# A change to a kernel

A Trainium2 kernel in raw Bass. Each change is traced through the code before it is run; then its result is given, and at the end why.

## The inputs

From the reference program:

~~~python
D_MODEL = 1024
BATCH = 1
SEQ = 1024
DEPTH = 1
DEC_BATCH = 8
DEC_SEQ = 8
PAST_LEN = 2048
PAGE_SIZE = 128
ATTN_HEADS = 8
HEAD_DIM = 64
ATTN_WIDTH = ATTN_HEADS * HEAD_DIM
N_KV_HEADS = 2
KV_GROUP = ATTN_HEADS // N_KV_HEADS
IDX_HEADS = 8
IDX_DIM = 64
INDEX_TOPK = 256
ROPE_THETA = 500000.0
Q_BLOCK = 128
CONV_CH = D_MODEL - ATTN_WIDTH
CONV_WIDTH = 31
D_FF = 4 * D_MODEL
RMS_EPS = 1e-6
LN_EPS = 1e-5
IN_SIZES = (ATTN_WIDTH, N_KV_HEADS * HEAD_DIM, N_KV_HEADS * HEAD_DIM,
            IDX_HEADS * IDX_DIM, IDX_DIM, IDX_HEADS, CONV_CH, CONV_CH)
D_IN = sum(IN_SIZES)
kernel_name = 'hymba_conformer_dsa_decoder_step'
_drawn_inputs = setup_inputs
def setup_inputs(seed: int = 0) -> dict:
    key = jax.random.key(seed)
    ks = jax.random.split(key, 24)
    n_pages = PAST_LEN // PAGE_SIZE
    n_used = DEC_BATCH * n_pages
    n_pool = n_used + n_used // 4
    nrm = jax.random.normal
    f32 = jnp.float32
    page_table = jax.random.permutation(ks[0], n_pool)[:n_used].reshape(DEC_BATCH, n_pages).astype(jnp.int32)
    return {
        'x_prompt': nrm(ks[1], (BATCH, SEQ, D_MODEL), f32),
        'x_sample': nrm(ks[2], (DEC_BATCH, DEC_SEQ, D_MODEL), f32),
        'cache_k': nrm(ks[3], (DEPTH, n_pool, PAGE_SIZE, N_KV_HEADS, HEAD_DIM), f32),
        'cache_v': nrm(ks[4], (DEPTH, n_pool, PAGE_SIZE, N_KV_HEADS, HEAD_DIM), f32),
        'cache_idx_k': nrm(ks[5], (DEPTH, n_pool, PAGE_SIZE, IDX_DIM), f32),
        'state_conv': 0.5 * nrm(ks[6], (DEPTH, DEC_BATCH, CONV_WIDTH - 1, CONV_CH), f32),
        'page_table': page_table,
        'norm_mix_pre': 1.0 + 0.05 * nrm(ks[7], (DEPTH, D_MODEL), f32),
        'w_in': nrm(ks[8], (DEPTH, D_MODEL, D_IN), f32) * D_MODEL ** -0.5,
        'conv_dw_w': nrm(ks[9], (DEPTH, CONV_WIDTH, CONV_CH), f32) * CONV_WIDTH ** -0.5,
        'conv_dw_b': 0.02 * nrm(ks[10], (DEPTH, CONV_CH), f32),
        'conv_ln_g': 1.0 + 0.05 * nrm(ks[11], (DEPTH, CONV_CH), f32),
        'conv_ln_b': 0.02 * nrm(ks[12], (DEPTH, CONV_CH), f32),
        'w_out': nrm(ks[13], (DEPTH, ATTN_WIDTH + CONV_CH, D_MODEL), f32) * (ATTN_WIDTH + CONV_CH) ** -0.5,
        'norm_mix_post': 1.0 + 0.05 * nrm(ks[14], (DEPTH, D_MODEL), f32),
        'norm_mlp_pre': 1.0 + 0.05 * nrm(ks[15], (DEPTH, D_MODEL), f32),
        'w_up': nrm(ks[16], (DEPTH, D_MODEL, D_FF), f32) * D_MODEL ** -0.5,
        'w_down': nrm(ks[17], (DEPTH, D_FF, D_MODEL), f32) * D_FF ** -0.5,
        'norm_mlp_post': 1.0 + 0.05 * nrm(ks[18], (DEPTH, D_MODEL), f32),
    }
def setup_inputs(seed=0):
    import zlib
    import numpy as np
    out = dict(_drawn_inputs(seed))
    spreads = {}
    factors = {'conv_ln_b': 3.777}
    for name, (base, spread) in spreads.items():
        noise = np.random.default_rng([zlib.crc32(name.encode()), seed]).standard_normal(out[name].shape)
        drawn = base * np.exp(spread * noise) if base else spread * noise
        out[name] = __import__('jax').numpy.asarray(drawn.astype(out[name].dtype))
    for name, factor in factors.items():
        out[name] = (out[name] * factor).astype(out[name].dtype)
    return out
~~~

## The kernel

This version passes the check below. Parts that the changes do not touch are left out, as marked.

~~~python
from contextlib import ExitStack
import numpy as np
import concourse.bass as bass
from concourse import mybir
F32 = mybir.dt.float32
BF16 = mybir.dt.bfloat16
U32 = mybir.dt.uint32
I32 = mybir.dt.int32
ALU = mybir.AluOpType
ACT = mybir.ActivationFunctionType
AX_X = mybir.AxisListType.X
P = 128
D = 1024
KC = D // P
SEQ = 1024
NB = 8
NT = 8
T = SEQ + NB * NT
RT = SEQ // P + 1
PAST = 2048
PAGE = 128
NPG = PAST // PAGE
RUN = PAST // P
KEYS = PAST + NT
HD = 64
NH = 8
NKV = 2
GRP = NH // NKV
TOPK = 256
CCH = 512
CC = CCH // P
CW = 31
# ... lines 33 to 40 left out
SCALE = HD ** -0.5
# ... lines 42 to 51 left out
SEL_BLOCKS = [i for i in range(SEQ // P) if P * (i + 1) > TOPK]
# ... lines 53 to 57 left out
SC_COLS = _o
MK_OFF = [P * (i * (i + 1) // 2) for i in range(SEQ // P)]
MK_COLS = P * (SEQ // P) * (SEQ // P + 1) // 2
# ... lines 61 to 67 stand in the diff
        ps = whole.enter_context(nc.psum_tensor("ps", [P, 8, 512], F32))
        bank = [ps[:, i, :] for i in range(8)]
        def sb_in(stack, name, shape, dt=F32):
            return stack.enter_context(nc.sbuf_tensor(name, shape, dt))
        def sem(name):
            return whole.enter_context(nc.semaphore(name))
        m = {}
        m["identf"] = sb_in(whole, "identf", [P, P])
        m["identb"] = sb_in(whole, "identb", [P, P], BF16)
        m["moT"] = sb_in(whole, "moT", [P, KC, T])
        m["gvec"] = sb_in(whole, "gvec", [P, 2 * KC + CC * 3])
# ... lines 79 to 82 left out
        with ExitStack() as qkv:
# ... lines 84 to 99 left out
            with ExitStack() as st:
# ... lines 101 to 103 left out
                with ExitStack() as s2:
                    phase_project(nc, s2, sem, sb_in, ps, bank, m, a, out)
                with ExitStack() as s2:
                    phase_select(nc, s2, sem, sb_in, ps, bank, m, a, out)
            with ExitStack() as st:
                phase_attend(nc, st, sem, sb_in, ps, bank, m, a, out)
        with ExitStack() as st:
            phase_out_mlp(nc, st, sem, sb_in, ps, bank, m, a, out)
def phase_project(nc, st, sem, sb_in, ps, bank, m, a, out):
    identf, hT, wring, gvec, neghalf = m["identf"], m["hT"], m["wring"], m["gvec"], m["neghalf"]
# ... lines 114 to 154 left out
    s_te = sem("p_te")
# ... lines 156 to 170 left out
    s_s = sem("p_s")
# ... lines 172 to 202 left out
    with nc.Block() as block:
        @block.sync
        def _(sp):
# ... lines 206 to 231 left out
        def _(pool):
# ... lines 233 to 296 left out
        def _(act):
            def sum_squares(i):
# ... lines 299 to 302 left out
                nc.scalar.activation(square[0:n, :], x[0:n, i % XB, :], ACT.Square,
                                     accum_out=ssq[0:n, i:i + 1]).then_inc(s_sq, 1)
            def normalise(i):
                n = rows_of(i)
                act.wait_ge(s_rs, i + 1)
                nc.scalar.activation(x[0:n, i % XB, :], x[0:n, i % XB, :], ACT.Copy,
                                     scale=rstd[0:n, i:i + 1]).then_inc(s_xn, 1)
# ... lines 310 to 351 left out
        def _(pe):
# ... lines 353 to 438 left out
        def _(dve):
# ... lines 440 to 449 left out
            def take_t(u):
# ... lines 451 to 455 left out
                if g == 0 and i == RT - 1:
                    dve.wait_ge(s_zero, 1)
                    for h2 in range(2):
                        for b2 in range(2):
                            rows = src[h2 * HD:(h2 + 1) * HD, :, :].rearrange("p c (r b t) -> p r c b t", b=2, t=NT)
# ... lines 461 to 471 left out
                elif g == 1:
                    nc.vector.tensor_copy(kiH[0:HD, cols], src[0:HD, 0, :])
                    nc.vector.tensor_copy(kiH[HD:P, cols], src[0:HD, 0, :])
                    if i == RT - 1:
                        rows = src[0:HD, 0, :].rearrange("p (r b t) -> p r b t", b=2, t=NT)
                        for b2 in range(2):
                            nc.vector.tensor_copy(kiN[b2 * HD:(b2 + 1) * HD, :, :], rows[:, :, b2, :])
                    last = nc.vector.tensor_copy(m["kT"][:, cols], src[:, 1, :])
# ... lines 480 to 501 left out
            for k, (i, h) in enumerate(steps):
# ... lines 503 to 506 left out
                if h == 0:
                    nc.vector.tensor_scalar(o, relus[:, k % 2, 0:n], w, None, ALU.mult).then_inc(s_acc, 1)
                else:
                    dve.wait_ge(s_acc, k)
                    nc.vector.scalar_tensor_tensor(out=o, in0=relus[:, k % 2, 0:n], scalar=w, in1=o,
                                                   op0=ALU.mult, op1=ALU.add).then_inc(s_acc, 1)
# ... lines 513 to 524 left out
def convolution(nc, m, s_cv):
    conv, u, dw, gvec = m["moT"][:, CC:KC, :], m["u"], m["dw"], m["gvec"]
    taps = [0]
    def convolve(dve, n):
        for k in range(taps[0], min(taps[0] + n, DVE_CC * CW)):
            c, j = divmod(k, CW)
            o, src = conv[:, c, 0:SEQ], u[:, c, j:j + SEQ]
            if j == 0:
                nc.vector.tensor_scalar(o, src, dw[:, c, 0:1], gvec[:, 2 * KC + c:2 * KC + c + 1],
                                        ALU.mult, ALU.add).then_inc(s_cv, 1)
            else:
                dve.wait_ge(s_cv, k)
                nc.vector.scalar_tensor_tensor(out=o, in0=src, scalar=dw[:, c, j:j + 1], in1=o,
                                               op0=ALU.mult, op1=ALU.add).then_inc(s_cv, 1)
            taps[0] = k + 1
    return convolve
def phase_select(nc, st, sem, sb_in, ps, bank, m, a, out):
    identf, hT, wring, gvec = m["identf"], m["hT"], m["wring"], m["gvec"]
    moT, mask, maskS, scoresS = m["moT"], m["mask"], m["maskS"], m["scoresS"]
    u, us = m["u"], m["us"]
    scores = moT[:, 0:CC, :].rearrange("p c t -> p (c t)")
    conv = moT[:, CC:KC, :]
    wq = sb_in(st, "wq", [P, KC, GRP_COLS[2]])
    SROWS = NB * NT
    QC = GRP_COLS[2]
# ... lines 550 to 555 stand in the diff
    cs = sb_in(st, "csq", [P, 2, RT, HALF])
    bits = sb_in(st, "bits", [P, 32], U32)
# ... lines 558 to 576 left out
    s_c = sem("s_c")
    s_w = [sem(f"s_w{i}") for i in range(3)]
    s_h = sem("s_h")
# ... lines 580 to 585 stand in the diff
    s_cand = sem("s_cand")
    s_keep = sem("s_keep")
    s_v = sem("s_v")
    s_next = sem("s_next")
    s_t = sem("s_t")
    s_tadd = sem("s_tadd")
    s_tr = sem("s_tr")
    s_te = sem("s_te")
# ... lines 594 to 602 left out
    s_un = sem("s_un")
# ... lines 604 to 622 left out
    HEV = 2
    with nc.Block() as block:
        @block.sync
        def _(sp):
# ... lines 627 to 638 left out
            sp.wait_ge(s_te, HEV + 1)
            sp.dma_start(out["conv_p"], tail[0:HIST, 0, :]).then_inc(s_ho, 16)
            sp.wait_ge(s_te, HEV + 2)
# ... lines 642 to 645 left out
        def _(pool):
# ... lines 647 to 649 left out
            pool.wait_ge(s_c, 16 * CONSTS)
# ... lines 651 to 663 left out
            last.then_inc(s_un, 1)
            for i in range(RT):
# ... lines 666 to 668 left out
                cos = cs[0:n, 0, i, :].unsqueeze(1).broadcast_to([n, NH, HALF])
                sin = cs[0:n, 1, i, :].unsqueeze(1).broadcast_to([n, NH, HALF])
# ... lines 671 to 674 left out
                nc.gpsimd.tensor_tensor(t[0], x1, cos, ALU.mult).then_inc(s_ro, 1)
                nc.gpsimd.tensor_tensor(t[1], x2, sin, ALU.mult).then_inc(s_ro, 1)
                nc.gpsimd.tensor_tensor(t[2], x2, cos, ALU.mult).then_inc(s_ro, 1)
                nc.gpsimd.tensor_tensor(t[3], x1, sin, ALU.mult).then_inc(s_ro, 1)
                pool.wait_ge(s_ro, 5 * i + 4)
# ... lines 680 to 685 stand in the diff
                act.wait_ge(s_tr, e + 1)
                hb = NB // HEV
                nc.scalar.copy(us[:, :, e * hb:(e + 1) * hb, 0:HIST],
                               bank[e].rearrange("p (c r) -> p c r", c=CC)[:, :, 0:hb * HIST].rearrange(
                                   "p c (b r) -> p c b r", b=hb)).then_inc(s_te, 1)
            def take_turn(i):
                n = rows_of(i)
                act.wait_ge(s_tq, i + 1)
                nc.scalar.activation(m["qT"][:, :, i * P:i * P + n],
                                     bank[i % 2].rearrange("p (c t) -> p c t", c=4)[:, :, 0:n], ACT.Copy,
                                     scale=SCALE).then_inc(s_tqe, 1)
            def take_q(i):
# ... lines 698 to 701 left out
                nc.scalar.copy(z[0:n, i % 3, :], bank[2 + i % 6][0:n, 0:QC]).then_inc(s_ze, 1)
            def take_u(q):
# ... lines 704 to 706 left out
                b0 = 2 + 2 * (q % 3)
# ... lines 708 to 715 left out
            for it in range(BITS):
                act.wait_ge(s_cand, it + 1)
                for j in ACT_SETS:
                    n, sc, mk = sets[j]
                    last = nc.scalar.activation(mk, sc, ACT.Sign, bias=cand[0:n, j:j + 1].bitcast(F32),
                                                accum_out=count[0:n, j:j + 1])
# ... lines 722 to 748 left out
        def _(pe):
# ... lines 750 to 809 left out
        def _(dve):
# ... lines 811 to 823 left out
            def count_all(which, against, op):
                for j in which:
                    n, sc, mk = sets[j]
                    last = nc.vector.tensor_scalar(mk, sc, against[0:n, j:j + 1].bitcast(F32), None, op, ALU.add,
                                                   accum_out=count[0:n, j:j + 1])
# ... lines 829 to 883 left out
            nc.vector.tensor_scalar(need[:], count[:], -1.0, float(TOPK), ALU.mult, ALU.add).then_inc(s_t, 1)
            dve.wait_ge(s_t, 1)
            dve.wait_ge(s_u, len(uunits))
            for q, j in enumerate(TIE_ORDER):
# ... lines 888 to 893 left out
                last.then_inc(s_t, 1)
                dve.wait_ge(s_t, 3 * q + 2)
                nc.vector.tensor_tensor_scan(order[0:n, 0:w], tie[q % 2][0:n, 0:w], tie[q % 2][0:n, 0:w], 0.0, ALU.add,
                                             ALU.max).then_inc(s_t, 1)
                dve.wait_ge(s_t, 3 * q + 3)
                nc.vector.scalar_tensor_tensor(out=tie[q % 2][0:n, 0:w], in0=order[0:n, 0:w], scalar=need[0:n, j:j + 1],
                                               in1=tie[q % 2][0:n, 0:w], op0=ALU.is_le, op1=ALU.mult).then_inc(s_t, 1)
                dve.wait_ge(s_t, 3 * q + 4)
                for s, dst, _ in tie_parts(j):
# ... lines 903 to 936 stand in the diff
    s_c = sem("a_c")
    s_vn = sem("a_vn")
# ... lines 939 to 941 left out
    s_vp = [sem(f"a_vp{i}") for i in range(2)]
    s_s = sem("a_s")
    s_m = sem("a_m")
    s_p = sem("a_p")
    s_t = sem("a_t")
# ... lines 947 to 955 stand in the diff
    s_sm = sem("a_sm")
    s_sp = sem("a_sp")
# ... lines 958 to 961 left out
    s_sa = sem("a_sa")
    s_sx = sem("a_sx")
# ... lines 964 to 970 stand in the diff
    s_var = sem("a_var")
    s_ve = sem("a_ve")
    s_rs = sem("a_rs")
    s_dg = sem("a_dg")
    s_bc = sem("a_bc")
    s_nm = sem("a_nm")
# ... lines 977 to 984 stand in the diff
    with nc.Block() as block:
        @block.sync
        def _(sp):
            sp.dma_start(ones[:], a["ones"]).then_inc(s_c, 16)
            for b in range(NB):
                sp.dma_start(vnew[:, b, :], v[b * NT:(b + 1) * NT, RT - 1, :]).then_inc(s_vn, 16)
        @block.gpsimd
        def _(pool):
            def load(cache, dst, b, s):
                pool.indirect_dma_start(out=dst, out_offset=None,
# ... lines 995 to 1005 stand in the diff
                r = rows_of(tiles[-1])
                if r < P:
                    nc.gpsimd.tensor_tensor(lnv[0:r, 1, tiles[-1]:tiles[-1] + 1], lnv[0:r, 0, tiles[-1]:tiles[-1] + 1],
                                            neghalf[0:r, :], ALU.pow)
                    tiles = tiles[:-1]
                cols = slice(tiles[0], tiles[-1] + 1)
                nc.gpsimd.tensor_tensor(lnv[:, 1, cols], lnv[:, 0, cols], neghalf[:].broadcast_to([P, len(tiles)]),
                                        ALU.pow).then_inc(s_rs, 1)
            def load_keys(pr):
# ... lines 1015 to 1044 stand in the diff
                    inverse_sigma(k - 1)
        @block.scalar
        def _(act):
# ... lines 1048 to 1085 stand in the diff
                if b >= 2 and q == 0:
                    act.wait_ge(s_ss, b // 2)
                nc.scalar.copy(kpT[:, b % 2, q * 512:(q + 1) * 512], bank[5 + e % 2]).then_inc(s_ke, 1)
            def squares(n):
# ... lines 1090 to 1093 left out
                nc.scalar.activation(sq[:, :, 0:w], conv[:, :, t0:t0 + w], ACT.Square).then_inc(s_sq, 1)
            def swish(n):
                t0, w = TCH[n]
                act.wait_ge(s_nm, n + 1)
                for c in range(CC):
# ... lines 1099 to 1101 left out
                    y = conv[:, c, t0:t0 + w]
                    g, b = gvec[:, 2 * KC + CC + c:2 * KC + CC + c + 1], gvec[:, 2 * KC + 2 * CC + c:2 * KC + 2 * CC + c + 1]
                    nc.scalar.activation(gate[:, q % CC, 0:w], y, ACT.Sigmoid, scale=g, bias=b)
                    nc.scalar.activation(y, y, ACT.Identity, scale=g, bias=b).then_inc(s_y, 1)
            def exponentials(k):
                act.wait_ge(s_sm, k + 1)
                if k >= 1:
# ... lines 1109 to 1114 stand in the diff
            for e in range(PT + 2):
                take_pages(e)
            exponentials(0)
# ... lines 1118 to 1127 left out
                if k >= 1:
                    swish(k - 1)
        @block.tensor
# ... lines 1131 to 1147 stand in the diff
                    for b in range(nb):
# ... lines 1149 to 1181 stand in the diff
                    pe.wait_ge(s_kp[b % 2], 16 * (b // 2 + 1))
                    if e >= 2:
                        pe.wait_ge(s_ke, e - 1)
                    if e % PT < 2 and pr >= 2:
                        pe.wait_ge(s_se, SP_TURNS * (pr - 1))
                    for j in range(4):
                        last = nc.tensor.transpose(bank[5 + e % 2][:, j * P:(j + 1) * P],
                                                   kpage[:, b % 2, (4 * q + j) * P:(4 * q + j + 1) * P],
                                                   identf[:])
# ... lines 1191 to 1205 left out
            def turn_probabilities(pr):
                pe.wait_ge(s_sp, pr + 1)
                pe.wait_ge(s_ke, PT * min(pr + 2, NPAIR))
                for q in range(SP_TURNS):
# ... lines 1210 to 1212 left out
                    for j in range(4 * q, min(4 * q + 4, NPG + 1)):
                        w = P if j < NPG else NT
                        last = nc.tensor.transpose(bank[5 + e % 2][0:w, (j % 4) * P:(j % 4 + 1) * P],
                                                   probS[:, j * P:j * P + w], identf[:])
                    last.then_inc(s_st, 1)
            def pair_values(pr):
                pe.wait_ge(s_se, SP_TURNS * (pr + 1))
                pe.wait_ge(s_vp[pr % 2], 16 * 2 * (pr // 2 + 1))
                if pr >= 1:
                    pe.wait_ge(s_cen, pr)
# ... lines 1223 to 1229 stand in the diff
                last.then_inc(s_so, 1)
            def channel_sums(n):
# ... lines 1232 to 1238 stand in the diff
                for c in range(CC):
                    last = nc.tensor.matmul(ln_wide[:, 0:w], ones[:], conv[:, c, t0:t0 + w],
                                            start=(c == 0), stop=(c == CC - 1))
                last.then_inc(s_sum, 1)
            def row_squares(n):
                pe.wait_ge(s_sq, n + 1)
                pe.wait_ge(s_sn, n + 2)
                for q, i in enumerate(ln_tiles[n]):
# ... lines 1247 to 1251 left out
            def spread_sigma(n):
                pe.wait_ge(s_dg, n + 1)
                for q, i in enumerate(ln_tiles[n]):
                    r = rows_of(i)
                    last = nc.tensor.matmul(ln_wide[:, q * P:q * P + r], ones[0:r, :], spread[0:r, q, 0:r],
# ... lines 1257 to 1263 stand in the diff
            for half in range(2):
                turn_pages(0, half)
            pair_scores(0)
            for half in range(2):
                turn_pages(1, half)
            for k in range(NPAIR):
# ... lines 1270 to 1280 left out
                nc.tensor.transpose(bank[7][:, P:2 * P], aoS[:, k % 2, :], identf[:]).then_inc(s_sa, 1)
# ... lines 1282 to 1284 left out
                    pe.wait_ge(s_sf, 2 * (k + 1))
                    spread_sigma(k - 1)
# ... lines 1287 to 1311 stand in the diff
                    if j >= 4:
                        dve.wait_ge(s_p, j - 3)
# ... lines 1314 to 1327 stand in the diff
                nc.vector.tensor_copy(bq[rows, :, kv, :, :].rearrange("p b g t -> p g b t"),
                                      qT[rows, :, SEQ:T].rearrange("p g (b t) -> p g b t", t=NT)).then_inc(s_bq, 1)
            def normalise(n):
                t0, w = TCH[n]
                dve.wait_ge(s_bc, n + 1)
                nc.vector.tensor_tensor(conv[:, :, t0:t0 + w], conv[:, :, t0:t0 + w],
                                        ln_wide[:, 0:w].unsqueeze(1).broadcast_to([P, CC, w]),
                                        ALU.mult).then_inc(s_nm, 1)
# ... lines 1336 to 1361 left out
            def swish_product(n):
                t0, w = TCH[n]
                for c in range(CC):
# ... lines 1365 to 1367 left out
                    nc.vector.tensor_tensor(y, y, gate[:, q % CC, 0:w], ALU.mult).then_inc(s_done, 1)
            def maximum(k):
                dve.wait_ge(s_ss, k + 1)
                nc.vector.tensor_reduce(sm[:, 0, k:k + 1], ps[:, 0:5, :].rearrange("p b n -> p (b n)")[:, 0:KEYS],
                                        AX_X, ALU.max, negate=True).then_inc(s_sm, 1)
            maximum(0)
            convolve(dve, DVE_CC * CW)
            for k in range(NPAIR):
                for q in range(SP_TURNS):
                    e = SP_TURNS * k + q
                    dve.wait_ge(s_st, e + 1)
# ... lines 1379 to 1385 stand in the diff
                                          bank[5 + e % 2].rearrange("p (b t) -> p b t", t=P)[0:w, 0:nj, :]
                                          ).then_inc(s_se, 1)
# ... lines 1388 to 1397 left out
                nc.vector.tensor_scalar(aoS[:, k % 2, :], bank[7][:, 0:P], sm[:, 2, k:k + 1], None,
                                        ALU.mult).then_inc(s_sn, 1)
                dve.wait_ge(s_sa, k + 1)
                for kv in range(NKV):
                    rows = slice(kv * HD, (kv + 1) * HD)
# ... lines 1403 to 1405 left out
                    nc.vector.tensor_copy(dst, src[:, :, kv, :, :]).then_inc(s_sf, 1)
# ... lines 1407 to 1411 left out
def phase_out_mlp(nc, st, sem, sb_in, ps, bank, m, a, out):
    identf, moT, gvec, neghalf = m["identf"], m["moT"], m["gvec"], m["neghalf"]
# ... lines 1414 to 1445 left out
    s_o = sem("o_o")
# ... lines 1447 to 1456 left out
    s_t = sem("o_t")
# ... lines 1458 to 1494 left out
    with nc.Block() as block:
        @block.sync
        def _(sp):
            def load(n, par, src, w):
                if not (isinstance(n, int) and n < 2):
                    sp.wait_ge(s_wlo, n - 1)
                sp.dma_start(wraw[:, par, :].rearrange("p (k n) -> p k n", n=w), src).then_inc(s_raw[par], 16)
# ... lines 1502 to 1527 left out
        def _(pool):
            def low(n, par, slot_of):
# ... lines 1530 to 1563 left out
        def _(act):
# ... lines 1565 to 1583 left out
            for s in range(RT + 2):
                if s < RT:
# ... lines 1586 to 1589 left out
                    nc.scalar.activation(y[0:r, s % 2, :], both(s)[0:r, :], ACT.Square,
                                         accum_out=stat[0:r, 0, 0, s:s + 1]).then_inc(s_q, 1)
                if 1 <= s <= RT:
# ... lines 1593 to 1596 left out
                    nc.scalar.activation(hrow[0:r, i % 2, :], x2[0:r, i, :], ACT.Square,
                                         accum_out=stat[0:r, 1, 0, i:i + 1]).then_inc(s_q2, 1)
                    act.wait_ge(s_r2, i + 1)
                    nc.scalar.activation(hrow[0:r, i % 2, :], x2[0:r, i, :], ACT.Copy,
                                         scale=stat[0:r, 1, 2, i:i + 1]).then_inc(s_hr, 1)
# ... lines 1602 to 1628 left out
            for i in range(RT):
# ... lines 1630 to 1633 left out
                nc.scalar.activation(hrow3[0:r, i % 2, :], both(i)[0:r, :], ACT.Square,
                                     accum_out=stat[0:r, 2, 0, i:i + 1]).then_inc(s_fq, 1)
        @block.tensor
        def _(pe):
            def product(o, wparts, xparts, first, last):
# ... lines 1639 to 1792 left out
    for pr in range(NB // 2):
# ... lines 1794 to 1865 left out
~~~

## The check

Each version is built for the chip and then run in the instruction-level simulator with its race detector on. The run must end, and the outputs must be finite and agree with the reference within bounds. A version can fail by a data race, a semaphore race, a deadlock, NaN or inf, wrong values, a read of memory that it has not written, or a refusal by the build. The simulator fills memory that was never written with NaN and refuses most reads of bytes that still belong to an earlier tile.

## Change 1, to the kernel above

~~~diff
--- before.py
+++ after.py
@@ -61,7 +61,7 @@
 ACT_SETS = (2, 5, 6)
 SIDE_PACE = 2.0
 DVE_CC = CC - 1
-CONV_PROMPT = (0, 0, 1, 1, 1, 2, 2, 2)
+CONV_PROMPT = (0, 0, 0, 0, 1, 1, 1, 2)
 NSET = len(SEL_BLOCKS) + 1
 def build(nc, a, out):
     with ExitStack() as whole:
@@ -550,6 +550,7 @@
     gate = sb_in(st, "gate", [P, 2, 384])
     unew = sb_in(st, "unew", [P, CC, SROWS])
     hist = sb_in(st, "hist", [NB * HIST // 2, 2, CCH])
+    tapS = sb_in(st, "tapS", [P, CC, NB, NT])
     tail = hist
     z = sb_in(st, "zq", [P, 3, QC])
     rt = sb_in(st, "rtq", [P, 2, 4, NH * HALF])
@@ -580,6 +581,7 @@
     s_ho = sem("s_ho")
     s_dw = sem("s_dw")
     s_cv = m["s_cv"] = sem("s_cv")
+    s_cs = sem("s_cs")
     s_init = sem("s_init")
     s_cnt = sem("s_cnt")
     s_acnt = sem("s_acnt")
@@ -680,6 +682,19 @@
                 nc.gpsimd.tensor_tensor(x1, t[0], t[1], ALU.subtract).then_inc(s_ro, 1)
                 pool.wait_ge(s_ro, 5 * i + 5)
                 nc.gpsimd.tensor_tensor(x2, t[2], t[3], ALU.add).then_inc(s_rot, 1)
+            pool.wait_ge(s_dw, 16)
+            pool.wait_ge(s_te, HEV)
+            pool.wait_ge(s_un, 1)
+            o = conv[:, :, SEQ:T].rearrange("p c (b t) -> p c b t", t=NT)
+            spread4 = lambda x: x.unsqueeze(2).unsqueeze(3).broadcast_to([P, CC, NB, NT])
+            for j in range(CW):
+                if j >= 1:
+                    pool.wait_ge(s_cs, 2 * j)
+                nc.gpsimd.tensor_tensor(tapS[:], us[:, :, :, j:j + NT], spread4(m["dw"][:, :, j]),
+                                        ALU.mult).then_inc(s_cs, 1)
+                pool.wait_ge(s_cs, 2 * j + 1)
+                nc.gpsimd.tensor_tensor(o, tapS[:], spread4(gvec[:, 2 * KC:2 * KC + CC]) if j == 0 else o,
+                                        ALU.add).then_inc(s_cs, 1)
         @block.scalar
         def _(act):
             def take_history(e):
@@ -903,34 +918,43 @@
                     last = nc.vector.tensor_tensor(dst, dst, shaped(j, tie[q % 2], s), ALU.add)
                 last.then_inc(s_tadd, 1)
 def phase_attend(nc, st, sem, sb_in, ps, bank, m, a, out):
-    gvec, neghalf, u, us, dw, s_cv = m["gvec"], m["neghalf"], m["u"], m["us"], m["dw"], m["s_cv"]
+    gvec, neghalf, u, dw, s_cv = m["gvec"], m["neghalf"], m["u"], m["dw"], m["s_cv"]
     conv = m["moT"][:, CC:KC, :]
     identf, identb, moT, mask, maskS = m["identf"], m["identb"], m["moT"], m["mask"], m["maskS"]
     qT, kT, v, repb = m["qT"], m["kT"], m["v"], m["repb"]
     NPAIR = NB // 2
     NBLK = SEQ // P
+    F32R = mybir.dt.float32r
     mx = sb_in(st, "mx", [P, 4])
     rsum = sb_in(st, "rsum", [P, 2, NH])
     rinv = sb_in(st, "rinv", [P, 2, NH])
-    ao = sb_in(st, "ao", [P, 2, GRP, NKV, HD])
     page_row = m["page_row"]
     kpage = sb_in(st, "kpage", [P, 2, RUN * P])
-    vpage = sb_in(st, "vpage", [P, 2, 2, RUN * P])
+    vpage0 = sb_in(st, "vpage0", [P, 2, RUN * P])
     kpT = sb_in(st, "kpT", [P, 2, PAST])
     vnew = sb_in(st, "vnew", [NT, NB, P])
     bq = sb_in(st, "bq", [P, NB, NKV, GRP, NT])
     probS = sb_in(st, "probS", [P, KEYS])
-    probST = sb_in(st, "probST", [P, NPG + 1, P])
+    late = sb_in(st, "late", [P, 2 * NKV * SEQ])
     sm = sb_in(st, "sm", [P, 3, NPAIR])
     aoS = sb_in(st, "aoS", [P, 2, P])
     ones = sb_in(st, "ones", [P, P])
-    tapS = sb_in(st, "tapS", [P, 2, CC, NB, NT])
     lnv = sb_in(st, "lnv", [P, 2, RT])
-    spread = sb_in(st, "spread", [P, 3, P])
-    gate = sb_in(st, "gate_ln", [P, CC, 384])
+    rwide = sb_in(st, "rwide", [P, GRP * P])
+    with ExitStack() as prompt:
+        qS = sb_in(prompt, "qS", [P, 2, NKV, GRP, P], F32R)
+        kH = sb_in(prompt, "kH", [P, NKV, SEQ], F32R)
+        kL = sb_in(prompt, "kL", [P, NKV, SEQ], F32R)
+    with ExitStack() as sample:
+        vpage1 = sb_in(sample, "vpage1", [P, 2, RUN * P])
+    vpage = [vpage0, vpage1]
     prob = kpT[:].rearrange("p s n -> p (s n)")[:, 0:3 * SEQ].rearrange("p (s n) -> p s n", s=3)
-    probT = probST[:].rearrange("p j t -> p (j t)")[:, 0:2 * SEQ].rearrange("p (s b t) -> p s b t", s=2, b=NBLK)
-    product = probS[:, 0:2 * SEQ].rearrange("p (s t) -> p s t", s=2)
+    probT = late[:].rearrange("p (s k b t) -> p s k b t", s=2, k=NKV, b=NBLK)
+    NST = (NPG + 1) * P
+    probST = late[:, 0:NST].rearrange("p (j t) -> p j t", t=P)
+    gate = late[:, NST:NST + CC * 384].rearrange("p (c t) -> p c t", c=CC)
+    spread = late[:, NST + CC * 384:NST + CC * 384 + 3 * P].rearrange("p (q t) -> p q t", t=P)
+    product = probS[:, 0:SEQ]
     sq = u[:, :, 0:384]
     ln_wide = bank[7][:, 0:384]
     ln_var = bank[7][:, 384:384 + RT]
@@ -947,9 +971,12 @@
     s_e = sem("a_e")
     s_o = sem("a_o")
     s_ri = sem("a_ri")
-    s_ao = sem("a_ao")
-    s_at = sem("a_at")
     s_am = sem("a_am")
+    s_kh = sem("a_kh")
+    s_kz = sem("a_kz")
+    s_kl = sem("a_kl")
+    s_qh = sem("a_qh")
+    s_ql = sem("a_ql")
     s_kt = sem("a_kt")
     s_ke = sem("a_ke")
     s_ss = sem("a_ss")
@@ -964,7 +991,6 @@
     s_sf = sem("a_sf")
     s_cp = sem("a_cp")
     s_ca = sem("a_ca")
-    s_cs = sem("a_cs")
     s_sum = sem("a_sum")
     s_cen = sem("a_cen")
     s_sq = sem("a_sq")
@@ -977,8 +1003,17 @@
     s_y = sem("a_y")
     s_done = sem("a_done")
     heads = [(i, g, kv) for i in reversed(range(NBLK)) for g in range(GRP) for kv in range(NKV)]
-    turns = [(j, b0, min(4, i + 1 - b0)) for j, (i, g, kv) in enumerate(heads) for b0 in range(0, i + 1, 4)]
-    turns_before = [len([1 for t in turns if t[0] < j]) for j in range(len(heads) + 1)]
+    NHD = len(heads)
+    WIDE = 10
+    turns, first_turn, wide_turn = [], [], []
+    for j in range(NHD + 3):
+        if 1 <= j <= NHD:
+            first_turn.append(len(turns))
+            turns += [(j - 1, b0, min(4, heads[j - 1][0] + 1 - b0)) for b0 in range(0, heads[j - 1][0] + 1, 4)]
+        if j >= WIDE and (j - WIDE) % NH == 0:
+            wide_turn.append(len(turns))
+            turns.append((j, 0, 0))
+    head_turns = [[e for e, t in enumerate(turns) if t[0] == j and t[2]] for j in range(NHD)]
     SP_TURNS = (NPG + 1 + 3) // 4
     PT = 2 * NPG // 4
     ln_tiles = [[i for i in range(RT) if t0 <= i * P < t0 + w] for t0, w in TCH]
@@ -995,11 +1030,14 @@
                                         in_=cache.rearrange("a (q r) c -> (a q) (r c)", r=RUN),
                                         in_offset=bass.IndirectOffsetOnAxis(ap=page_row[:, b:b + 1], axis=0)
                                         ).then_inc(s, 16)
+            for kv in range(NKV):
+                nc.gpsimd.memset(kL[(1 - kv) * HD:(2 - kv) * HD, kv, :].bitcast(F32), 0.0).then_inc(s_kz, 1)
+            pool.wait_ge(s_kz, NKV)
             nc.gpsimd.memset(bq[:], 0.0).then_inc(s_z, 1)
             for b in range(2):
                 load(a["cache_k"], kpage[:, b, :], b, s_kp[b])
-            for b in range(4):
-                load(a["cache_v"], vpage[:, b // 2, b % 2, :], b, s_vp[b // 2])
+            for b in range(2):
+                load(a["cache_v"], vpage0[:, b, :], b, s_vp[0])
             def inverse_sigma(n):
                 pool.wait_ge(s_ve, n + 1)
                 tiles = ln_tiles[n]
@@ -1015,30 +1053,25 @@
                 for b in (2 * pr, 2 * pr + 1):
                     pool.wait_ge(s_kt, NPG // 4 * (b - 1))
                     load(a["cache_k"], kpage[:, b % 2, :], b, s_kp[b % 2])
-            for j in range(CW):
-                o = conv[:, CC - 1, 0:SEQ]
-                pool.wait_ge(s_cp, j + 1)
-                if j == 0:
-                    nc.gpsimd.tensor_copy(o, product[:, 0, :]).then_inc(s_ca, 1)
-                else:
-                    pool.wait_ge(s_ca, j)
-                    nc.gpsimd.tensor_tensor(o, o, product[:, j % 2, :], ALU.add).then_inc(s_ca, 1)
-            o = conv[:, :, SEQ:T].rearrange("p c (b t) -> p c b t", t=NT)
-            bias = gvec[:, 2 * KC:2 * KC + CC]
-            spread4 = lambda x: x.unsqueeze(2).unsqueeze(3).broadcast_to([P, CC, NB, NT])
-            for j in range(CW):
-                tap = tapS[:, j % 2, :, :, :]
-                if j >= 2:
-                    pool.wait_ge(s_cs, 2 * j - 2)
-                nc.gpsimd.tensor_tensor(tap, us[:, :, :, j:j + NT], spread4(dw[:, :, j]), ALU.mult).then_inc(s_cs, 1)
-                pool.wait_ge(s_cs, 2 * j + 1)
-                nc.gpsimd.tensor_tensor(o, tap, spread4(bias) if j == 0 else o, ALU.add).then_inc(s_cs, 1)
+            c = CC - 1
+            o = conv[:, c, 0:SEQ]
+            nc.gpsimd.tensor_scalar(o, u[:, c, 0:SEQ], dw[:, c, 0:1], gvec[:, 2 * KC + c:2 * KC + c + 1],
+                                    ALU.mult, ALU.add).then_inc(s_ca, 1)
+            for j in range(1, CW):
+                pool.wait_ge(s_ca, j)
+                nc.gpsimd.tensor_scalar(product, u[:, c, j:j + SEQ], dw[:, c, j:j + 1], 0.0,
+                                        ALU.mult, ALU.add).then_inc(s_cp, 1)
+                pool.wait_ge(s_cp, j)
+                nc.gpsimd.tensor_tensor(o, o, product, ALU.add).then_inc(s_ca, 1)
+            pool.wait_ge(s_s, NHD)
+            for b in (2, 3):
+                load(a["cache_v"], vpage1[:, b % 2, :], b, s_vp[1])
             load_keys(1)
             for k in range(NPAIR):
                 if 1 <= k < NPAIR - 1:
                     pool.wait_ge(s_so, k)
                     for b in (2 * k + 2, 2 * k + 3):
-                        load(a["cache_v"], vpage[:, (k + 1) % 2, b % 2, :], b, s_vp[(k + 1) % 2])
+                        load(a["cache_v"], vpage[(k + 1) % 2][:, b % 2, :], b, s_vp[(k + 1) % 2])
                 if k + 2 < NPAIR:
                     load_keys(k + 2)
                 if k >= 1:
@@ -1048,38 +1081,47 @@
             def take_turn(e):
                 j, b0, nb = turns[e]
                 act.wait_ge(s_t, e + 1)
-                if j >= 2:
-                    act.wait_ge(s_o, j - 1)
-                nc.scalar.copy(probT[:, j % 2, b0:b0 + nb, :],
+                if j >= 4:
+                    act.wait_ge(s_o, j // 2 - 1)
+                nc.scalar.copy(probT[:, j // 2 % 2, j % 2, b0:b0 + nb, :],
                                bank[4 + e % 2].rearrange("p (b t) -> p b t", t=P)[:, 0:nb, :]).then_inc(s_e, 1)
-            def tap_product(j):
-                if j == 0:
-                    act.wait_ge(s_c, 16)
-                if j >= 2:
-                    act.wait_ge(s_ca, j - 1)
-                c = CC - 1
-                nc.scalar.activation(product[:, j % 2, :], u[:, c, j:j + SEQ], ACT.Identity,
-                                     scale=dw[:, c, j:j + 1],
-                                     bias=gvec[:, 2 * KC + c:2 * KC + c + 1] if j == 0 else 0.0).then_inc(s_cp, 1)
-            for j, (i, g, kv) in enumerate(heads):
-                n = P * (i + 1)
-                act.wait_ge(s_m, j + 1)
-                if j >= 3:
-                    act.wait_ge(s_t, turns_before[j - 2])
-                r = j // NH
-                if j % NH == 0 and r >= 2:
-                    act.wait_ge(s_ri, r - 1)
-                nc.scalar.activation(prob[:, j % 3, 0:n],
-                                     ps[:, 2 * (j % 2):2 * (j % 2) + 2, :].rearrange("p b n -> p (b n)")[:, 0:n],
-                                     ACT.Exp, bias=mx[:, j % 4:j % 4 + 1],
-                                     accum_out=rsum[:, r % 2, g * NKV + kv:g * NKV + kv + 1]).then_inc(s_p, 1)
-                if j >= 1:
-                    for e in range(turns_before[j - 1], turns_before[j]):
+            def take_wide(r):
+                act.wait_ge(s_t, wide_turn[r] + 1)
+                if r >= 1:
+                    act.wait_ge(s_am, r)
+                nc.scalar.copy(rwide[:], bank[4 + wide_turn[r] % 2]).then_inc(s_e, 1)
+            def query_high(r):
+                i = heads[r * NH][0]
+                if r >= 2:
+                    act.wait_ge(s_s, NH * (r - 1))
+                for kv in range(NKV):
+                    rows = slice(kv * HD, (kv + 1) * HD)
+                    nc.scalar.copy(qS[rows, r % 2, kv, :, :], qT[rows, :, i * P:(i + 1) * P]).then_inc(s_qh, 1)
+            query_high(0)
+            for kv in range(NKV):
+                for half in (kv, 1 - kv):
+                    nc.scalar.copy(kH[half * HD:(half + 1) * HD, kv, :], kT[kv * HD:(kv + 1) * HD, 0:SEQ]).then_inc(s_kh, 1)
+            for j in range(NHD + 3):
+                if j < NHD:
+                    i, g, kv = heads[j]
+                    n = P * (i + 1)
+                    act.wait_ge(s_m, j + 1)
+                    if j >= 3:
+                        act.wait_ge(s_t, head_turns[j - 3][-1] + 1)
+                    r = j // NH
+                    if j % NH == 0 and r >= 2:
+                        act.wait_ge(s_ri, r - 1)
+                    nc.scalar.activation(prob[:, j % 3, 0:n],
+                                         ps[:, 2 * (j % 2):2 * (j % 2) + 2, :].rearrange("p b n -> p (b n)")[:, 0:n],
+                                         ACT.Exp, bias=mx[:, j % 4:j % 4 + 1],
+                                         accum_out=rsum[:, r % 2, g * NKV + kv:g * NKV + kv + 1]).then_inc(s_p, 1)
+                    if j % NH == 2 and r + 1 < NBLK:
+                        query_high(r + 1)
+                if 1 <= j <= NHD:
+                    for e in head_turns[j - 1]:
                         take_turn(e)
-                if 1 <= j <= CW:
-                    tap_product(j - 1)
-            for e in range(turns_before[len(heads) - 1], len(turns)):
-                take_turn(e)
+                if j >= WIDE and (j - WIDE) % NH == 0:
+                    take_wide((j - WIDE) // NH)
             def take_pages(e):
                 act.wait_ge(s_kt, e + 1)
                 b, q = e // (NPG // 4), e % (NPG // 4)
@@ -1109,6 +1151,7 @@
                     act.wait_ge(s_st, SP_TURNS * k)
                 else:
                     act.wait_ge(s_ca, CW)
+                    act.wait_ge(s_e, len(turns))
                 nc.scalar.activation(probS[:], ps[:, 0:5, :].rearrange("p b n -> p (b n)")[:, 0:KEYS], ACT.Exp,
                                      bias=sm[:, 0, k:k + 1], accum_out=sm[:, 1, k:k + 1]).then_inc(s_sp, 1)
             act.wait_ge(s_t, len(turns))
@@ -1131,17 +1174,20 @@
         def _(pe):
             def scores(j):
                 i, g, kv = heads[j]
+                if j % NH == 0:
+                    pe.wait_ge(s_ql, 2 * (j // NH + 1))
                 if j >= 2:
                     pe.wait_ge(s_p, j - 1)
+                q = qS[:, j // NH % 2, kv, g, :]
                 for c, (s, n) in enumerate(key_chunks(P * (i + 1))):
                     o = bank[2 * (j % 2) + c][:, 0:n]
                     nc.tensor.matmul(o, identb[:], mask[:, MK_OFF[i] + s:MK_OFF[i] + s + n], start=True, stop=False)
-                    last = nc.tensor.matmul(o, qT[kv * HD:(kv + 1) * HD, g, i * P:(i + 1) * P],
-                                            kT[kv * HD:(kv + 1) * HD, s:s + n], start=False, stop=True)
+                    nc.tensor.matmul(o, q, kH[:, kv, s:s + n], start=False, stop=False)
+                    last = nc.tensor.matmul(o, q, kL[:, kv, s:s + n], start=False, stop=True)
                 last.then_inc(s_s, 1)
             def turn(j):
                 pe.wait_ge(s_p, j + 1)
-                for e in range(turns_before[j], turns_before[j + 1]):
+                for e in head_turns[j]:
                     _, b0, nb = turns[e]
                     if e >= 2:
                         pe.wait_ge(s_e, e - 1)
@@ -1149,33 +1195,40 @@
                         last = nc.tensor.transpose(bank[4 + e % 2][:, b * P:(b + 1) * P],
                                                    prob[:, j % 3, (b0 + b) * P:(b0 + b + 1) * P], identf[:])
                     last.then_inc(s_t, 1)
-            def values(j):
-                i, g, kv = heads[j]
-                pe.wait_ge(s_e, turns_before[j + 1])
-                r = j // NH
-                if j % NH == 0 and r >= 2:
+            def values(pair):
+                i, g, _ = heads[2 * pair]
+                pe.wait_ge(s_e, head_turns[2 * pair + 1][-1] + 1)
+                r = pair // GRP
+                if g == 0 and r >= 2:
                     pe.wait_ge(s_am, r - 1)
-                h = g * NKV + kv
                 for b in range(i + 1):
-                    last = nc.tensor.matmul(bank[6 + r % 2][:, h * HD:(h + 1) * HD], probT[:, j % 2, b, :],
-                                            v[:, b, kv * HD:(kv + 1) * HD], start=(b == 0), stop=(b == i))
+                    for kv in range(NKV):
+                        last = nc.tensor.matmul(bank[6 + r % 2][kv * HD:(kv + 1) * HD, g * P:(g + 1) * P],
+                                                v[:, b, kv * HD:(kv + 1) * HD], probT[:, pair % 2, kv, b, :],
+                                                start=(b == 0), stop=(b == i))
                 last.then_inc(s_o, 1)
-            def turn_out(r):
-                pe.wait_ge(s_ao, r + 1)
+            def widen(r):
+                e = wide_turn[r]
+                pe.wait_ge(s_ri, r + 1)
+                pe.wait_ge(s_e, e - 1)
                 for g in range(GRP):
-                    last = nc.tensor.transpose(bank[6 + r % 2][:, g * P:(g + 1) * P],
-                                               ao[:, r % 2, g, :, :].rearrange("p k d -> p (k d)"), identf[:])
-                last.then_inc(s_at, 1)
-            for j in range(len(heads) + 2):
-                if j < len(heads):
+                    for kv in range(NKV):
+                        h = g * NKV + kv
+                        last = nc.tensor.matmul(bank[4 + e % 2][kv * HD:(kv + 1) * HD, g * P:(g + 1) * P],
+                                                rinv[:, r % 2, h:h + 1].broadcast_to([P, HD]), identf[:],
+                                                start=True, stop=True)
+                last.then_inc(s_t, 1)
+            pe.wait_ge(s_kh, 2 * NKV)
+            pe.wait_ge(s_kl, NKV)
+            for j in range(NHD + 3):
+                if j < NHD:
                     scores(j)
-                if 1 <= j <= len(heads):
+                if 1 <= j <= NHD:
                     turn(j - 1)
-                if j >= 2:
-                    values(j - 2)
-                    if (j - 2) % NH == 2 and (j - 2) // NH >= 1:
-                        turn_out((j - 2) // NH - 1)
-            turn_out(NBLK - 1)
+                if j >= 3 and j % 2 == 1:
+                    values((j - 3) // 2)
+                if j >= WIDE and (j - WIDE) % NH == 0:
+                    widen((j - WIDE) // NH)
             def turn_pages(pr, half):
                 for e in range(PT * pr + PT // 2 * half, PT * pr + PT // 2 * (half + 1)):
                     b, q = e // (NPG // 4), e % (NPG // 4)
@@ -1223,7 +1276,7 @@
                 for b2 in range(2):
                     for j in range(NPG + 1):
                         w = P if j < NPG else NT
-                        vals = vpage[:, pr % 2, b2, j * P:(j + 1) * P] if j < NPG else vnew[:, 2 * pr + b2, :]
+                        vals = vpage[pr % 2][:, b2, j * P:(j + 1) * P] if j < NPG else vnew[:, 2 * pr + b2, :]
                         last = nc.tensor.matmul(bank[7][b2 * HD:(b2 + 1) * HD, 0:P],
                                                 probST[0:w, j, b2 * HD:(b2 + 1) * HD], vals,
                                                 start=(j == 0), stop=(j == NPG))
@@ -1232,7 +1285,6 @@
                 t0, w = TCH[n]
                 pe.wait_ge(s_cv, DVE_CC * CW)
                 pe.wait_ge(s_ca, CW)
-                pe.wait_ge(s_cs, 2 * CW)
                 pe.wait_ge(s_sf, 2 * (n + 1))
                 if n >= 1:
                     pe.wait_ge(s_nm, n)
@@ -1257,7 +1309,7 @@
                                             start=True, stop=True)
                 last.then_inc(s_bc, 1)
             pe.wait_ge(s_e, len(turns))
-            pe.wait_ge(s_p, len(heads))
+            pe.wait_ge(s_p, NHD)
             pe.wait_ge(s_am, NBLK)
             pe.wait_ge(s_bq, 2)
             pe.wait_ge(s_vn, 16 * NB)
@@ -1287,25 +1339,32 @@
         @block.vector
         def _(dve):
             convolve = m["convolve"]
-            def finish(r):
+            def invert(r):
                 dve.wait_ge(s_p, NH * (r + 1))
                 nc.vector.reciprocal(rinv[:, r % 2, :], rsum[:, r % 2, :]).then_inc(s_ri, 1)
-                dve.wait_ge(s_ri, r + 1)
-                dve.wait_ge(s_o, NH * (r + 1))
-                if r >= 2:
-                    dve.wait_ge(s_at, r - 1)
-                nc.vector.tensor_tensor(ao[:, r % 2, :, :, :].rearrange("p g k d -> p (g k) d"),
-                                        bank[6 + r % 2].rearrange("p (h d) -> p h d", d=HD),
-                                        rinv[:, r % 2, :].unsqueeze(2).broadcast_to([P, NH, HD]),
-                                        ALU.mult).then_inc(s_ao, 1)
             def place(r):
                 i = heads[r * NH][0]
-                dve.wait_ge(s_at, r + 1)
-                nc.vector.tensor_copy(moT[:, 0:GRP, i * P:(i + 1) * P],
-                                      bank[6 + r % 2].rearrange("p (g t) -> p g t", t=P)).then_inc(s_am, 1)
-            dve.wait_ge(s_c, 16)
-            for j in range(len(heads) + 2):
-                if j < len(heads):
+                dve.wait_ge(s_e, wide_turn[r] + 1)
+                dve.wait_ge(s_o, GRP * (r + 1))
+                nc.vector.tensor_tensor(moT[:, 0:GRP, i * P:(i + 1) * P],
+                                        bank[6 + r % 2].rearrange("p (g t) -> p g t", t=P),
+                                        rwide[:].rearrange("p (g t) -> p g t", t=P), ALU.mult).then_inc(s_am, 1)
+            def query_low(r):
+                i = heads[r * NH][0]
+                for kv in range(NKV):
+                    rows, low = slice(kv * HD, (kv + 1) * HD), slice((1 - kv) * HD, (2 - kv) * HD)
+                    dve.wait_ge(s_qh, NKV * r + kv + 1)
+                    nc.vector.tensor_tensor(qS[low, r % 2, kv, :, :], qT[rows, :, i * P:(i + 1) * P],
+                                            qS[rows, r % 2, kv, :, :], ALU.subtract).then_inc(s_ql, 1)
+            dve.wait_ge(s_kz, NKV)
+            query_low(0)
+            for kv in range(NKV):
+                rows = slice(kv * HD, (kv + 1) * HD)
+                dve.wait_ge(s_kh, 2 * kv + 1)
+                nc.vector.tensor_tensor(kL[rows, kv, :], kT[rows, 0:SEQ], kH[rows, kv, :],
+                                        ALU.subtract).then_inc(s_kl, 1)
+            for j in range(NHD + 6):
+                if j < NHD:
                     i, g, kv = heads[j]
                     n = P * (i + 1)
                     dve.wait_ge(s_s, j + 1)
@@ -1314,14 +1373,13 @@
                     nc.vector.tensor_reduce(mx[:, j % 4:j % 4 + 1],
                                             ps[:, 2 * (j % 2):2 * (j % 2) + 2, :].rearrange("p b n -> p (b n)")[:, 0:n],
                                             AX_X, ALU.max, negate=True).then_inc(s_m, 1)
+                    if j % NH == 3 and j // NH + 1 < NBLK:
+                        query_low(j // NH + 1)
                     convolve(dve, CONV_PROMPT[i])
-                if j >= 2:
-                    if (j - 2) % NH == 1 and (j - 2) // NH >= 1:
-                        finish((j - 2) // NH - 1)
-                    if (j - 2) % NH == 4 and (j - 2) // NH >= 1:
-                        place((j - 2) // NH - 1)
-            finish(NBLK - 1)
-            place(NBLK - 1)
+                if j >= 8 and j % NH == 0:
+                    invert(j // NH - 1)
+                if j >= 12 and j % NH == 4:
+                    place(j // NH - 1)
             dve.wait_ge(s_z, 1)
             for kv in range(NKV):
                 rows = slice(kv * HD, (kv + 1) * HD)
@@ -1379,7 +1437,7 @@
                     if q == 0 and k >= 1:
                         dve.wait_ge(s_so, k)
                     if e == 0:
-                        dve.wait_ge(s_o, len(heads))
+                        dve.wait_ge(s_o, NHD // NKV)
                     nj = min(4, NPG + 1 - 4 * q)
                     w = P if nj > 1 else NT
                     nc.vector.tensor_copy(probST[0:w, 4 * q:4 * q + nj, :],
~~~

### Trace

1. Hunks in order.
- `CONV_PROMPT`: convolution taps per prompt head.
- `phase_select`: `tapS` (4*8*8*4 = 1024 B per partition), `s_cs`, and a Pool loop into `conv[:, :, SEQ:T]`.
- `phase_attend` buffers: `ao`, `tapS`, and the separate `spread`, `gate` and `probST` go. `late`, `rwide`, `qS`/`kH`/`kL` (float32r), `vpage0` and `vpage1` come.
- Semaphores: `s_ao`, `s_at` go; `s_kh`, `s_kz`, `s_kl`, `s_qh`, `s_ql` come. `turns` gains wide turns.
- Pool: zeroing of `kL`, the last channel's taps, the later `vpage1` load.
- ACT: `query_high`, the `kH` copies, `take_wide`; `tap_product` goes.
- PE: split scores, paired values into banks 6 and 7, `widen` into banks 4 and 5.
- DVE: `invert`, `place`, `query_low`, the `kL` subtraction; `dve.wait_ge(s_c, 16)` goes.

2. `CONV_PROMPT` sums to 5, so 40 taps over 64 heads. `convolve(dve, DVE_CC * CW)` takes what remains of the 93. Closed.

3. Select-phase taps. Does Pool read `us` early? It waits `s_te >= 2` (history halves) and `s_un >= 1` (new rows); `s_dw >= 16` covers the weights. j=0: mult makes `s_cs` 1, wait 1, add makes 2. j=1 waits 2. j=30 waits 60, then 61, and ends at 62. The target is `moT[:, CC:KC, SEQ:T]`; DVE's `convolve` writes 0:SEQ and `scores` is `moT[:, 0:CC]`. The next phase starts in another block, so dropping the PE's `s_cs` wait loses nothing.

4. Aliases. `late` has 4096 floats. `probST` takes 2176, `gate` 1536, `spread` 384: exactly 4096. `probT` is 2*2*8*128 = 4096. DVE waits `s_o >= 32` before overwriting with `probST`, and there are 32 pairs. `vpage1` (16384 B) lies over `qS` and `kH` (8192 B each); Pool waits `s_s >= 64` first, after every score matmul. The ACT and DVE writers of those bytes precede the scores by `s_ql`, `s_kh` and `s_kl`. Attend-phase growth: removed 4096+32768+8704+2048+1536+6144 = 55296 B; added 16384+16384+2048+24576 = 59392 B; net 4096 B. The total cannot be formed from the printed lines.

5. Split scores. For kv=0, `qS` rows 0:64 are high and 64:128 low; `kH` carries high keys in both halves, giving q*k_h. `kL` has k minus k_h in rows 0:64 and zeros below, giving q_h*k_l. Only the product of two small residues is missing. For kv=1 the halves swap, and `for half in (kv, 1 - kv)` makes increment 3 the row half that DVE reads after `s_kh >= 3`. Zeros: Pool raises `s_kz`, DVE waits 2, and PE waits `s_kl >= 2`, so it follows them. Both inputs of each subtraction start on the same partition. The float32r operands are written as float32r, except the zeros, whose bits are the same.

6. `qS` reuse. `query_high(2)` runs at head 10 and waits `s_s >= 8`, so heads 0-7 have read slot 0. `query_low(2)` waits `s_qh` 5 and 6. Score 16 waits `s_ql >= 6`. Last: `query_high(7)` at head 50 waits 48, and head 56 waits `s_ql >= 16`. Ordered.

7. Turn numbering. Heads 0-7 have i=7, two turns each. Head 8 (i=6) takes 16, 17, head 9 takes 18, 19, and j=10 adds wide turn 20. PE emits `turn(9)` then `widen(0)`; ACT takes the same order. `widen(0)` waits `s_e >= 19`, which frees bank 4 of turn 18. The last wide turn is at j=66, inside `range(67)`. `turns_before` is replaced by `head_turns[...][-1] + 1`, which counts wide turns correctly.

8. Values. `values(0)` at j=3 waits for heads 0 and 1. Output is v.T by probability: partitions kv*64 + d, columns g*128. The kv groups interleave in one bank with two open groups. The Trainium skill's PSUM page states that clearing is per bank and per 32-partition quadrant, and 0-63 and 64-127 are different quadrants. The g groups run one after another, with data kept. `take_turn` for head 4 waits `s_o >= 1`, so pair 0 has left slot 0; for head 63 it waits 30, pair 29. Bank 6 for r=2 waits `s_am >= 1`.

9. Normalising. `widen` yields rinv[query] on each of 64 output partitions. `invert(r)` runs at DVE j=8r+8, `widen(r)` at PE j=8r+10, `place(r)` at DVE j=8r+12. Can this lock? Score 12 needs `s_p >= 11`, available from ACT trip 10; ACT then takes wide turn 0, needing PE trip 10, whose `s_ri >= 1` comes from DVE trip 8. No cycle. `take_wide(1)` waits `s_am >= 1`. `invert(2)` overwrites `rinv` slot 0 after `s_p >= 24`, hence after score 23 and the earlier `widen(0)` at j=10. The final `invert` is at j=64 and `place` at 68, inside 70.

10. Pool taps. j=0 makes `s_ca` 1; j=1 waits 1, mult makes `s_cp` 1, wait 1, add makes `s_ca` 2; j=30 ends at 31 = CW. `exponentials(0)` waits `s_ca >= 31` before writing over `product`, and also `s_e`. Closed.

11. Removed waits. `sp.dma_start(ones[:], a["ones"]).then_inc(s_c, 16)` is still the only load of `ones`. Before the change two printed waits used it: `dve.wait_ge(s_c, 16)` ahead of the head loop, and `act.wait_ge(s_c, 16)` in `tap_product`. Both are gone. Who reads `ones`? In the printed lines, PE: `channel_sums` with `ones[:]` as the stationary operand, and `spread_sigma` with `ones[0:r, :]`. `channel_sums` waits `s_cv`, `s_ca`, `s_sf` and `s_nm`. `spread_sigma` waits `s_dg`. The PE waits before the sample part are `s_e`, `s_p`, `s_am`, `s_bq` and `s_vn`. Formerly `s_am` and `s_cv` from DVE carried the order of `s_c` to PE.

12. Does `s_vn >= 128` carry it instead? It counts the eight `vnew` DMAs issued from the same SP queue after `ones`. The Trainium skill's DMA page says completion is not FIFO per issuing engine, and only the full 16 means that all of a DMA's data has landed. Those DMAs span 8 rows, `ones` 128, so even the engines used differ. Nothing printed in the new code waits on `s_c`. PE lines 1191-1205, 1247-1251 and 1270-1284 are partly left out and could hold one; no printed line shows it.

13. Forecast. Arithmetic, slots and counts close. The fault that follows from the printed lines is the unordered pair in steps 11 and 12: the DMA write of `ones` against PE's read in `channel_sums(0)`. A detector working by order rather than by timing should report it, however long before the read the load lands. Lesser risks are the unsummed space and the builder's view of the bitcast zeros. A data race is expected first.

Verdict before the run: it fails with a data race (chance of passing: 30 in 100).

### Result

The version failed with a data race.

~~~text
RaceCondition: Single-core race (core 0)
READ(ones) without proper synchronization with prior op WRITE(ones) that updates a_c to 16, but this READ only waited on a_c >= 0. The prior op is SDMA packets on HWDGE queue of SP (qSPDynamicHW) engines 0,1,2,3,4,5,6,7,8,9,10,11,12,13,14,15 (#68 on engine 0).
Prior Instruction I-3281 :  SP DMACopy out=[dt.float32@ones_set:[[128, 128], [1, 128]]] in=[dt.float32@in_ones_set:[[128, 128], [1, 128]]] queue=qSPDynamicHW mode=Copy oob_is_err=True cce_op=AluOpType.bypass single_packet=False ant_dge_precooked=True  update:S[a_c]+=16
Current Instruction I-5617 :  PE Matmult wait:S[a_sf]>=2 out=[dt.float32@ps_set+3584:[[4096, 128], [1, 384]]] in=[dt.float32@moT_set+4352:[[8704, 128], [1, 384]], dt.float32@ones_set:[[128, 128], [1, 128]]] start_tensor_calc=True stop_tensor_calc=False tile_size=(128, 128) tile_position=(0, 0) 
~~~

## Trying a fix

Steps 11 and 12 of the trace found this fault. The message's `WRITE(ones)`, which updates `a_c` to 16, is the SP load; its read, I-5617, is the first matmul of `channel_sums(0)`, waiting `a_sf` >= 2. A repair must put one wait on `s_c` before PE's reads.

~~~diff
--- before.py
+++ after.py
@@ -1309,4 +1309,5 @@
                                             start=True, stop=True)
                 last.then_inc(s_bc, 1)
+            pe.wait_ge(s_c, 16)
             pe.wait_ge(s_e, len(turns))
             pe.wait_ge(s_p, NHD)
~~~

The new wait stands on PE ahead of the sample part, so `channel_sums` and `spread_sigma` both follow the full count of 16 from the only load of `ones`. SP issues that load first and waits for nothing, so no cycle can form. The build already fits, since the simulator reached this matmul. The remaining risk is a second race or wrong values later in the sample part, such as the aliases in `late`. Chance of passing: 77 in 100.

The patched version passed the check.

The run confirms that one wait on `s_c` ahead of PE's sample part closes the race and that no second fault shows; the patched version was not run on a chip. The patch cures the fault and undoes nothing of the change. It stands before page transposes and pair scores that do not read `ones`, so it orders slightly more than needed; the head of `channel_sums` is a later place for it.

## Why change 1 failed

The rule is that a reader on another engine must be ordered behind the load's full count of 16, or behind the full count of a later DMA of the same queue whose strongly ordered increments come from every engine that the load uses; it comes from the message and from the Trainium skill's DMA page. PE had never waited on `s_c` in a printed line. Before the change the DVE and ACT waits protected its reads through later semaphores: `s_am` and `s_cv` from DVE, and `s_cp` followed by `s_ca` from ACT and Pool.

On a chip PE's `s_vn` wait does not carry the order either. PE's `s_vn` wait counts eight-row DMAs. By the page's rule these use the lowest 8 engines, whose strongly ordered increments cover only those engines' share of `ones`; engines 8 to 15 stay uncovered by them. The whole prompt part runs in between, so a stale read is improbable. Not run.

The trace in hindsight. Steps 11 and 12 decided it: step 11 listed the removed waits and asked who reads `ones`, and step 12 rejected `s_vn` as a substitute. Step 12 left open whether the omitted PE lines hold a wait on `s_c`; "only waited on a_c >= 0" settles that none stood before the read. The patched version, which adds one wait, settles the other doubts of step 13 for the build and simulator: the space total and the bitcast zeros. The closing of step 3, on block order, rested on the phase boundary, and the passing run raised no objection to it.

To carry over. When a rewrite removes a wait on a load's semaphore, list every reader of that buffer on every engine, because a wait on one engine may have ordered another engine's reads through later semaphores.
